# A change to a kernel

A Trainium2 kernel in raw Bass. Each change is traced through the code before it is run; then its result is given, and at the end why.

## The inputs

From the reference program:

~~~python
D_MODEL = 1024
BATCH = 1
SEQ = 128
DEPTH = 2
DEC_BATCH = 1
DEC_SEQ = 512
PAST_LEN = 128
GRID_W = 64
D_MIX = D_MODEL
SSD_WIDTH = D_MIX // 2
SSD_HEAD_DIM = 64
SSD_HEADS = SSD_WIDTH // SSD_HEAD_DIM
SSD_GROUPS = 2
SSD_STATE = 64
SSD_CONV = 5
SSD_CHUNK = 128
SSD_XBC = SSD_WIDTH + 2 * SSD_GROUPS * SSD_STATE
MLA_WIDTH = D_MIX - SSD_WIDTH
MLA_V_DIM = 64
MLA_HEADS = MLA_WIDTH // MLA_V_DIM
MLA_NOPE_DIM = 64
MLA_ROPE_DIM = 32
MLA_Q_RANK = 384
MLA_KV_RANK = 256
ROPE_THETA = 10000.0
Q_BLOCK = 128
D_FF = 2816
N_EXPERTS = 8
TOP_K = 2
D_FF_EXPERT = 1408
N_DENSE_LAYERS = (DEPTH + 1) // 2
N_MOE_LAYERS = DEPTH // 2
N_MOD = 6
EPS = 1e-6
IN_COLS = SSD_WIDTH + SSD_XBC + 2 * SSD_HEADS + MLA_Q_RANK + MLA_KV_RANK + MLA_ROPE_DIM
kernel_name = "hybrid_ssd_mla_prefix_diffusion_step"
~~~

The reference program's inputs, by name, type and shape:

~~~text
x_prompt: float32 [1, 128, 1024]
x_sample: float32 [1, 512, 1024]
cache_ckv: float32 [1, 2, 128, 256]
cache_krope: float32 [1, 2, 128, 32]
state_ssm: float32 [1, 2, 2, 8, 64, 64]
c: float32 [1, 1024]
c_ctx: float32 [1024]
w_mod: float32 [2, 1024, 6144]
b_mod: float32 [2, 6144]
norm_pre_mix: float32 [2, 1024]
norm_post_mix: float32 [2, 1024]
norm_pre_ffn: float32 [2, 1024]
norm_post_ffn: float32 [2, 1024]
w_in: float32 [2, 1024, 1968]
conv_w: float32 [2, 5, 768]
conv_b: float32 [2, 768]
dt_bias: float32 [2, 2, 8]
a_log: float32 [2, 2, 8]
d_skip: float32 [2, 8]
ssd_norm: float32 [2, 512]
q_norm: float32 [2, 384]
w_uq: float32 [2, 384, 768]
kv_norm: float32 [2, 256]
w_ukv: float32 [2, 256, 1024]
mla_norm: float32 [2, 512]
w_out: float32 [2, 1024, 1024]
ffn_w_gate: float32 [1, 1024, 2816]
ffn_w_up: float32 [1, 1024, 2816]
ffn_w_down: float32 [1, 2816, 1024]
moe_router: float32 [1, 1024, 8]
moe_w_gate: float32 [1, 8, 1024, 1408]
moe_w_up: float32 [1, 8, 1024, 1408]
moe_w_down: float32 [1, 8, 1408, 1024]
~~~

## The kernel

This version passes the check below. Parts that the changes do not touch are left out, as marked.

~~~python
from contextlib import ExitStack
import concourse.bass as bass
from concourse import mybir
F32 = mybir.dt.float32
F32R = mybir.dt.float32r
U32 = mybir.dt.uint32
ALU = mybir.AluOpType
ACT = mybir.ActivationFunctionType
AX_X = mybir.AxisListType.X
P = 128
D = 1024
KD = D // P
# ... lines 13 to 41 left out
class Signal:
    def __init__(self, nc, ctx, name):
        self.sem = ctx.enter_context(nc.semaphore(name))
# ... lines 45 to 49 left out
    def at(self, n):
        return self.sem, self.base + n
# ... lines 52 to 255 left out
def stage_pre_norm(p, l, which, hT, split=None, weights=None, clear=None):
    nc = p.nc
    dg, tr, ev, far_ev, hi_done, lo_done = (p.sig(n) for n in (
        "pn_diagonal", "pn_turned", "pn_evicted", "pn_far_out", "weights_hi", "weights_lo"))
    with ExitStack() as own:
        diagonal = p.sb(f"pn_diagonal{l}{which}", [P, 2, P], ctx=own)
        hf = p.sb(f"pn_h{l}{which}", [P, 2, KD, P], ctx=own) if split else None
        with nc.Block() as block:
# ... lines 264 to 275 left out
            def _(act):
                for b in range(TB):
                    s = SEQ_OF[b]
                    act.wait_ge(*tr.at(b + 1))
                    if split and b >= 2:
                        act.wait_ge(*lo_done.at(b - 1))
# ... lines 282 to 307 left out
            def _(dve):
# ... lines 309 to 312 left out
                def low(b):
                    dve.wait_ge(*hi_done.at(b + 1))
                    dve.tensor_tensor(of_block(split[1], b), hf[:, b % 2], of_block(split[0], b).bitcast(F32),
                                      ALU.subtract).then_inc(*lo_done.up())
                spread(0)
                spread(1)
                for b in range(TB):
                    s = SEQ_OF[b]
                    dve.wait_ge(*tr.at(b + 1))
                    if split and b >= 2:
                        dve.wait_ge(*lo_done.at(b - 1))
# ... lines 324 to 348 left out
class InWeights:
# ... lines 350 to 352 left out
    def __init__(self, p, l, raw_room, ctx):
# ... lines 354 to 358 left out
        self.landed, (self.hi_done, self.lo_done) = own[0:2], own[2:4]
# ... lines 360 to 364 left out
    def load(self, sp, i):
        lo, hi = self.PIECES[i]
        if i >= 2:
            sp.wait_ge(*self.lo_done.at(i - 1))
# ... lines 369 to 373 left out
    def split_lo(self, pool, i):
        pool.wait_ge(*self.hi_done.at(i + 1))
        pool.tensor_tensor(self.view(self.lo, i), self.view(self.raw, i), self.view(self.hi, i).bitcast(F32),
                           ALU.subtract).then_inc(*self.lo_done.up())
def stage_in_proj(p, l, w, h_hi, h_lo, t):
# ... lines 379 to 389 left out
    with ExitStack() as own:
# ... lines 391 to 394 left out
        with nc.Block() as block:
# ... lines 396 to 438 left out
            def _(pe):
                for g, (i, j, half) in enumerate(groups):
                    pe.wait_ge(*w.lo_done.at(i + 1))
# ... lines 442 to 1107 left out
def gate_rows(p, pe, l, which, gr_ps, gr_ev, first_bank=0):
# ... lines 1109 to 1113 left out
def stage_out_proj(p, l, t):
    nc, io = p.nc, p.io
    landed, small = [p.sig(f"weights_landed{i}") for i in range(2)], p.sig("wo_small")
    hi_done, lo_done, y_out = p.sig("weights_hi"), p.sig("weights_lo"), p.sig("yt_out")
# ... lines 1118 to 1123 left out
    with ExitStack() as own:
# ... lines 1125 to 1138 left out
        with nc.Block() as block:
            @block.sync
            def _(sp):
# ... lines 1142 to 1144 left out
                for i in range(4):
                    if i >= 2:
                        sp.wait_ge(*lo_done.at(i - 1))
# ... lines 1148 to 1150 left out
            def _(pool):
                pool.wait_ge(*landed[0].at(16))
                pool.tensor_copy(w_hi[:, 0], raw[:, 0]).then_inc(*hi_done.up())
                for i in range(4):
                    pool.wait_ge(*hi_done.at(i + 1))
                    pool.tensor_tensor(w_lo[:, i], raw[:, i % 2], w_hi[:, i].bitcast(F32),
                                       ALU.subtract).then_inc(*lo_done.up())
# ... lines 1158 to 1189 left out
            def _(pe):
# ... lines 1191 to 1202 left out
                for b in range(TB):
# ... lines 1204 to 1208 left out
                    for i in range(4):
                        pe.wait_ge(*lo_done.at(i + 1))
# ... lines 1211 to 1286 left out
        before = sb("before", [P, MAX_BLOCKS, NE])
# ... lines 1288 to 1320 left out
                        pe.wait_ge(*turned_act.at(b - 1))
                        pe.wait_ge(*turned_dve.at(b - 1))
                    for k in range(KD):
                        last = pe.transpose(p.psum[:, 4 + 2 * (b % 2) + k // 4, (k % 4) * P:(k % 4 + 1) * P],
                                            hT[:, k, b * P:(b + 1) * P], p.ident[:])
                    last.then_inc(*ht_ps.up())
                pe.wait_ge(*mask_ready.at(1))
                pe.wait_ge(*strict_ready.at(1))
                for b in range(TB + 1):
                    for j in range(min(b + 1, TB)):
                        last = pe.matmul(p.psum[:, 1, b * NE:(b + 1) * NE], strict[:] if j == b else p.ones[:],
                                         mask[:, j, :], start=(j == 0), stop=(j == min(b, TB - 1)))
                last.then_inc(*pos_ps.up())
            @block.scalar
            def _(act):
                for b in range(TB):
                    act.wait_ge(*ht_ps.at(b + 1))
                    act.activation(ht[:, b, 0:512], p.psum[:, 4 + 2 * (b % 2)], ACT.Copy).then_inc(*turned_act.up())
                act.wait_ge(*best.at(1))
                act.activation(e2[:], diff[:], ACT.Exp).then_inc(*e2_done.up())
            @block.vector
            def _(dve):
                link = chained(dve_c)
                dve.wait_ge(*lg_ps.at(1))
                link(dve, dve.tensor_copy(lg[:], p.psum[:, 0, 0:TB * NE].rearrange("p (b e) -> p b e", b=TB)))
                for b in range(TB):
                    link(dve, dve.max(top[:, b], lg[:, b]))
                    link(dve, dve.max_index(idx[:, b], top[:, b], lg[:, b]))
                link(dve, dve.tensor_copy(idf[:], idx[:]))
                dve.tensor_tensor(diff[:], top[:, :, 1], top[:, :, 0], ALU.subtract).then_inc(*best.up())
                dve.wait_ge(*iota_done.at(2))
                for n in range(2):
                    link(dve, dve.tensor_tensor(hit[:, n], insert_dim(iota[:], 1, TB),
                                                idf[:, :, n].to_broadcast([P, TB, NE]), ALU.is_equal))
                dve.tensor_tensor(mask[:], hit[:, 0], hit[:, 1], ALU.add).then_inc(*mask_ready.up())
                for b in range(TB):
                    dve.wait_ge(*ht_ps.at(b + 1))
                    dve.tensor_copy(ht[:, b, 512:D], p.psum[:, 5 + 2 * (b % 2)]).then_inc(*turned_dve.up())
                dve.wait_ge(*pos_ps.at(1))
                link(dve, dve.tensor_copy(cnt[:], p.psum[:, 1, TB * NE:(TB + 1) * NE]))
                link(dve, dve.tensor_scalar(nb[:], cnt[:], 0.5, None, ALU.is_gt))
                for j in range(1, (T + SL - 1) // SL):
                    link(dve, dve.tensor_scalar(part[:], cnt[:], j * SL + 0.5, None, ALU.is_gt))
                    link(dve, dve.tensor_tensor(nb[:], nb[:], part[:], ALU.add))
                link(dve, dve.tensor_tensor_scan(end[:], p.ones[:, 0:NE], nb[:], 0.0, ALU.mult, ALU.add))
                link(dve, dve.tensor_tensor(start[:], end[:], nb[:], ALU.subtract))
                link(dve, dve.tensor_scalar(start[:], start[:], float(SL), float(SL), ALU.mult, ALU.add))
                link(dve, dve.tensor_tensor(place[:], p.psum[:, 1, 0:TB * NE].rearrange("p (b e) -> p b e", b=TB),
                                            insert_dim(start[:], 1, TB), ALU.add))
                for n in range(2):
                    link(dve, dve.tensor_tensor(chosen[:, n], hit[:, n], place[:], ALU.mult))
                link(dve, dve.tensor_reduce(slot_f[:], chosen[:], AX_X, ALU.add))
                dve.tensor_copy(r["slot"][:], slot_f[:]).then_inc(*slots_ready.up())
                link(dve, dve.tensor_tensor(before[:], insert_dim(end[:], 1, MAX_BLOCKS),
                                            iota_b[:].to_broadcast([P, MAX_BLOCKS, NE]), ALU.is_le))
                link(dve, dve.tensor_reduce(eb[:], before[:], AX_X, ALU.add))
                link(dve, dve.tensor_scalar(eb[:], eb[:], float(NE - 1), None, ALU.min))
                link(dve, dve.tensor_tensor(fresh[:, 1:], eb[:, 1:], eb[:, 0:MAX_BLOCKS - 1], ALU.not_equal))
                link(dve, dve.memset(fresh[:, 0:1], 1.0))
                link(dve, dve.tensor_copy(r["table"][:, 0:MAX_BLOCKS], eb[0:1, :]))
                link(dve, dve.tensor_copy(r["table"][:, MAX_BLOCKS:2 * MAX_BLOCKS], fresh[0:1, :]))
                link(dve, dve.tensor_copy(r["table"][:, 2 * MAX_BLOCKS:2 * MAX_BLOCKS + 1], end[0:1, NE - 1:NE]))
                dve.wait_ge(*e2_done.at(1))
                share = r["share"]
                link(dve, dve.tensor_scalar(share[:, 0], e2[:], 1.0, None, ALU.add))
                link(dve, dve.reciprocal(share[:, 0], share[:, 0]))
                link(dve, dve.tensor_tensor(share[:, 1], e2[:], share[:, 0], ALU.mult))
    p.close_stage()
G_PIECES = 2 * FT
PIECES = G_PIECES + KD
SLOT = [i % 4 for i in range(G_PIECES)] + [2, 3, 0, 1, 2, 3, 2, 3]
PAIR = [i % 4 for i in range(G_PIECES)] + [2, 3, 0, 1, 2, 3, 2, 3]
def last_user(table, i):
    for j in range(i - 1, i - 1 - PIECES, -1):
        if table[j % PIECES] == table[i]:
            return j
GW = 256
GROUPS = [(c, min(c + GW, FE), D // (2 * (min(c + GW, FE) - c))) for c in range(0, FE, GW)]
NGR = len(GROUPS)
GROUP_PIECES = [(g, j) for g, (_, _, deep) in enumerate(GROUPS) for j in range(KD // deep)]
GROUP_LAST = [max(i for i, (of, _) in enumerate(GROUP_PIECES) if of == g) for g in range(NGR)]
# ... lines 1402 to 1408 stand in the diff
LANDINGS = [(0, 1), (1, 2), (2, 4), (4, 8), (8, 12), (12, 16), (16, 20), (20, 22), (22, 26), (26, SPLIT), (SPLIT, EXPERT_PIECES)]
LANDING_OF = [n for n, (lo, hi) in enumerate(LANDINGS) for _ in range(lo, hi)]
def stage_sparse_experts(p, l, r):
    nc, io = p.nc, p.io
    sem = p.sig
    N, WG = EXPERT_PIECES, NGR - SPLIT_GROUPS
    raw_in = [sem(f"ex_raw_in{first}_") for first, _ in LANDINGS]
    hi_done, lo_done, piece_done = sem("ex_hi_done"), sem("ex_lo_done"), sem("ex_piece_done")
    gate_act, hid, ht_done, hh_done, hl_done, whole_done = (sem(f"ex_{n}") for n in (
        "gate_act", "hid", "hid_turned", "hid_hi", "hid_lo", "hid_whole"))
# ... lines 1419 to 1425 stand in the diff
        own_raw = N - TB
        raw = sb("raw", [P, own_raw, D])
        wh, wl = sb("wh", [P, RING, D], F32R), sb("wl", [P, RING, D], F32R)
        he_hi, he_lo = sb("he_hi", [P, KD, SL], F32R), sb("he_lo", [P, KD, SL], F32R)
        hh, hl = sb("hh", [P, SPLIT_F, SL], F32R), sb("hl", [P, SPLIT_F, SL], F32R)
        whole = sb("whole", [P, WHOLE_F, SL])
        sg, hf = sb("sg", [P, GW]), sb("hf", [P, GW])
        xg, ysb = sb("xg", [P, D]), sb("ysb", [P, D])
        spare = sb("spare", [P, len(credit)])
        def raw_of(i):
            return raw[:, i] if i < own_raw else p.x[:, i - own_raw]
        def source(e, i):
            if i < GU:
                return io["moe_gate_up"][bass.ds(e, 1), i].rearrange("o p c -> p (o c)")
            f = i - GU
            return io["moe_w_down"][0, bass.ds(e, 1), f * P:(f + 1) * P, :].rearrange("o p c -> p (o c)")
        def slot_rows(first):
            return r["slots"][bass.ds(first, SL)]
        def n_blocks(eng):
            return eng.value_load(r["table"][0:1, 2 * MAX_BLOCKS:2 * MAX_BLOCKS + 1], min_val=1, max_val=MAX_BLOCKS)
        with nc.Block() as block:
            @block.sync
            def _(sp):
                sp.wait_ge(r["dispatched"], 16 * 2 * TB)
                sp.wait_ge(*zeroed.at(len(credit) + 1))
                n = n_blocks(sp)
                with sp.Fori(0, MAX_BLOCKS) as b:
                    with sp.If(b < n):
                        e = sp.value_load(r["table"][0:1, bass.ds(b, 1)], min_val=0, max_val=NE - 1)
                        fresh = sp.value_load(r["table"][0:1, bass.ds(b + MAX_BLOCKS, 1)], min_val=0, max_val=1)
                        sp.wait_ge(*x_turned.at(b + 1))
                        sp.dma_start(xg[:], slot_rows((b + 1) * SL)).then_inc(*x_in.up(16))
                        for i in range(N):
                            if i < SPLIT:
                                sp.wait_ge(*lo_done.at(b * SPLIT + i + 1))
                            else:
                                sp.wait_ge(*piece_done.at(b * N + i + 1))
                            sp.dma_start(raw_of(i), source(e, i), cond=fresh).then_inc(*raw_in[LANDING_OF[i]].up(16))
                sp.wait_ge(*x_turned.at(n + 1))
                sp.dma_start(xg[:], slot_rows((n + 1) * SL)).then_inc(*x_in.up(16))
            @block.scalar
            def _(act):
                def take_tokens():
                    for j in range(2):
                        act.activation(he_hi[:, 4 * j:4 * j + 4].rearrange("p k s -> p (k s)"),
                                       p.psum[:, 6 + j], ACT.Copy).then_inc(*he_hi_done.up(1))
                def take_outputs():
                    for half in range(2):
                        act.activation(ysb[:, half * 512:(half + 1) * 512], p.psum[:, half], ACT.Copy).then_inc(*y_out.up(1))
                act.wait_ge(*zeroed.at(len(credit) + 1))
                act.dma_start(r["slots"][0:SL], ysb[:]).then_inc(*y_stored.up(16))
                n = n_blocks(act)
                act.wait_ge(*x_turned.at(2))
                take_tokens()
                with act.Fori(0, MAX_BLOCKS) as b:
                    with act.If(b < n):
                        def gate(g):
                            lo, hi, _ = GROUPS[g]
                            act.wait_ge(*piece_done.at((b + 1) * N + GROUP_LAST[g] + 1))
                            act.wait_ge(*hid.at(b * NGR + g + 2))
                            act.activation(sg[:, 0:hi - lo], p.psum[:, 2 + g % 2, 0:hi - lo], ACT.Silu).then_inc(*gate_act.up(1))
                        def take_hidden(g):
                            lo, hi, _ = GROUPS[g]
                            src = p.psum[:, 4 + g % 2, 0:hi - lo].rearrange("p (f s) -> p f s", s=P)
                            act.wait_ge(*ht_done.at(b * NGR + g + 2))
                            if g < SPLIT_GROUPS:
                                act.activation(hh[:, lo // P:hi // P], src, ACT.Copy).then_inc(*hh_done.up(1))
                            else:
                                act.activation(whole[:, lo // P - SPLIT_F:hi // P - SPLIT_F], src,
                                               ACT.Copy).then_inc(*whole_done.up(1))
                        for i in range(SPLIT):
                            lo, hi = LANDINGS[LANDING_OF[i]]
                            act.wait_ge(*raw_in[LANDING_OF[i]].at(16 * (hi - lo) * (b + 1)))
                            act.wait_ge(*piece_done.at(b * N + (SPLIT + i - RING + 1 if i < RING else N + i - RING + 1)))
                            act.activation(wh[:, i % RING], raw_of(i), ACT.Copy).then_inc(*hi_done.up(1))
                            if i == RING - 1:
                                act.wait_ge(*piece_done.at((b + 1) * N))
                                act.wait_ge(*y_stored.at(16 * (b + 1)))
                                take_outputs()
                                act.wait_ge(*y_out.at(2 * (b + 1)))
                                act.dma_start(slot_rows(b * SL), ysb[:]).then_inc(*y_stored.up(16))
                            if i >= 7 and (i - 7) % 4 == 0 and (i - 7) // 4 < NGR - 1:
                                gate((i - 7) // 4)
                                if i > 7:
                                    take_hidden((i - 7) // 4 - 1)
                            if i == GU + 3:
                                gate(NGR - 1)
                                take_hidden(NGR - 2)
                        take_hidden(NGR - 1)
                        act.wait_ge(*x_turned.at(b + 3))
                        take_tokens()
                act.wait_ge(*piece_done.at((n + 1) * N))
                act.wait_ge(*y_stored.at(16 * (n + 1)))
                take_outputs()
                act.wait_ge(*y_out.at(2 * (n + 1)))
                act.dma_start(slot_rows(n * SL), ysb[:]).then_inc(r["y_last"], 16)
            @block.tensor
            def _(pe):
                def turn_tokens():
                    for k in range(KD):
                        last = pe.transpose(p.psum[:, 6 + k // 4, (k % 4) * P:(k % 4 + 1) * P],
                                            xg[:, k * P:(k + 1) * P], p.ident[:])
                    last.then_inc(*x_turned.up(1))
                n = n_blocks(pe)
                pe.wait_ge(*zeroed.at(len(credit) + 1))
                pe.wait_ge(*x_in.at(16))
                turn_tokens()
                with pe.Fori(0, MAX_BLOCKS) as b:
                    with pe.If(b < n):
# ... lines 1535 to 1544 stand in the diff
                            last.then_inc(*ht_done.up(1))
                        pe.wait_ge(*he_lo_done.at(2 * (b + 1)))
                        for i, (g, q) in enumerate(GROUP_PIECES):
                            lo, hi, deep = GROUPS[g]
                            width = 2 * (hi - lo)
                            pe.wait_ge(*lo_done.at((b + 1) * SPLIT + i + 1))
                            if q == 0:
                                pe.wait_ge(*hid.at(b * NGR + g + 1))
                            for j in range(deep):
                                k = q * deep + j
                                cols = slice(j * width, (j + 1) * width)
                                for m, (h, w) in enumerate(((he_hi, wh), (he_lo, wh), (he_hi, wl))):
                                    last = pe.matmul(p.psum[:, 2 + g % 2, 0:width], h[:, k], w[:, i % RING, cols],
                                                     start=(k == 0 and m == 0), stop=(k == KD - 1 and m == 2))
                            last.then_inc(*piece_done.up(1))
                            if k == KD - 1 and g >= 1:
                                turn_hidden(g - 1)
                        pe.wait_ge(*y_out.at(2 * (b + 1)))
                        for f in range(FT):
# ... lines 1564 to 1570 stand in the diff
                                pe.wait_ge(*whole_done.at((b + 1) * WG + (f - SPLIT_F) // 2 + 1))
                            for half in range(2):
                                cols = slice(half * 512, (half + 1) * 512)
                                if f < SPLIT_F:
                                    for m, (h, w) in enumerate(((hh, wh), (hl, wh), (hh, wl))):
                                        last = pe.matmul(p.psum[:, half], h[:, f], w[:, i % RING, cols],
                                                         start=(f == 0 and m == 0), stop=False)
                                else:
                                    last = pe.matmul(p.psum[:, half], whole[:, f - SPLIT_F], raw_of(i)[:, cols],
                                                     start=False, stop=(f == FT - 1))
                            last.then_inc(*piece_done.up(1))
                            if f == 3:
                                turn_hidden(NGR - 1)
                            if f == 5:
                                pe.wait_ge(*x_in.at(16 * (b + 2)))
                                turn_tokens()
            @block.vector
            def _(dve):
                def take_tokens(done):
                    for j in range(2):
                        dve.wait_ge(*he_hi_done.at(2 * done + j + 1))
                        part = slice(4 * j, 4 * j + 4)
                        dve.tensor_tensor(he_lo[:, part].rearrange("p k s -> p (k s)"), p.psum[:, 6 + j],
                                          he_hi[:, part].bitcast(F32).rearrange("p k s -> p (k s)"),
                                          ALU.subtract).then_inc(*he_lo_done.up(1))
                for j, (signal, count) in enumerate(credit.items()):
                    dve.memset(spare[:, j:j + 1], 0.0).then_inc(*signal.up(count))
                dve.memset(ysb[:], 0.0).then_inc(*zeroed.up(1))
                dve.engine_nop().then_inc(*zeroed.up(len(credit)))
                n = n_blocks(dve)
                take_tokens(0)
                with dve.Fori(0, MAX_BLOCKS) as b:
                    with dve.If(b < n):
                        def hidden(g):
                            lo, hi, _ = GROUPS[g]
                            w = hi - lo
                            dve.wait_ge(*gate_act.at(b * NGR + g + 1))
                            dve.wait_ge(*ht_done.at(b * NGR + g + 1))
                            dve.tensor_tensor(hf[:, 0:w], p.psum[:, 2 + g % 2, w:2 * w], sg[:, 0:w], ALU.mult).then_inc(*hid.up(1))
                        def low_hidden(g):
                            lo, hi, _ = GROUPS[g]
                            part = slice(lo // P, hi // P)
                            src = p.psum[:, 4 + g % 2, 0:hi - lo].rearrange("p (f s) -> p f s", s=P)
                            dve.wait_ge(*hh_done.at(b * SPLIT_GROUPS + g + 1))
                            dve.tensor_tensor(hl[:, part], src, hh[:, part].bitcast(F32), ALU.subtract).then_inc(*hl_done.up(1))
                        for i in range(SPLIT):
                            dve.wait_ge(*hi_done.at(b * SPLIT + i + 1))
                            dve.tensor_tensor(wl[:, i % RING], raw_of(i), wh[:, i % RING].bitcast(F32),
                                              ALU.subtract).then_inc(*lo_done.up(1))
                            if i >= 7 and (i - 7) % 4 == 0 and (i - 7) // 4 < NGR - 1:
                                g = (i - 7) // 4
                                hidden(g)
                                if g >= 1:
                                    low_hidden(g - 1)
                            if i == GU + 3:
                                hidden(NGR - 1)
                        take_tokens(b + 1)
    p.close_stage()
def stage_combine(p, l, r):
    nc, io = p.nc, p.io
    gr_ps, gr_ev, sq2, m2, r2, res, stored = (p.sig(n) for n in (
        "gate_ps", "gate_out", "out_squares", "out_mean", "out_root", "residual", "y_stored"))
    fetched = [p.sig(f"co_fetched{b}") for b in range(TB)]
    mixed, x_back = p.sig("co_mixed"), p.sig("co_x_back")
    dve_c = p.sig("dve_chain")
    with ExitStack() as own:
        def sb(name, shape):
            return p.sb(f"co_{name}{l}", shape, ctx=own)
        got = sb("got", [P, TB, 2, D])
        junk, rows, upd = sb("junk", [P, 512]), sb("rows", [P, 2, D]), sb("upd", [P, 2, D])
        stat2, rstd2 = sb("stat2", [P, TB, 2]), sb("rstd2", [P, TB])
        def mix(b):
            return got[:, b, 0].rearrange("p (a c) -> p a c", a=2)
        with nc.Block() as block:
            @block.gpsimd
            def _(pool):
                pool.wait_ge(r["y_last"], 16)
                for b in range(TB):
                    for j in range(2):
                        pool.indirect_dma_start(
                            out=got[:, b, j], out_offset=None, in_=r["slots"],
                            in_offset=bass.IndirectOffsetOnAxis(ap=r["slot"][:, j, b:b + 1], axis=0)
                            ).then_inc(*fetched[b].up(16))
            @block.sync
            def _(sp):
                sp.dma_start(p.x[:], r["kept_x"].rearrange("(b p) d -> p b d", p=P)).then_inc(*x_back.up(16))
                for b in range(TB):
                    sp.wait_ge(*res.at(b + 1))
                    out = io["y_sample"][0, b * P:(b + 1) * P] if b < LB else io["y_prompt"][0]
                    sp.dma_start(out, p.x[:, b]).then_inc(*stored.up(16))
                sp.wait_ge(*stored.at(16 * TB))
            @block.scalar
            def _(act):
                for b in range(TB):
                    act.wait_ge(*mixed.at(b + 1))
                    for half in range(2):
                        act.activation(junk[:], mix(b)[:, half], ACT.Square,
                                       accum_out=stat2[:, b, half:half + 1]).then_inc(*sq2.up())
                        act.wait_ge(*sq2.at(2 * b + half + 1))
                    act.wait_ge(*m2.at(b + 1))
                    act.activation(rstd2[:, b:b + 1], stat2[:, b, 0:1], ACT.Sqrt).then_inc(*r2.up())
            @block.tensor
            def _(pe):
                gate_rows(p, pe, l, 1, gr_ps, gr_ev)
            @block.vector
            def _(dve):
                link = chained(dve_c)
                def blend(b):
                    dve.wait_ge(*fetched[b].at(32))
                    link(dve, dve.tensor_scalar(got[:, b, 0], got[:, b, 0], r["share"][:, 0, b:b + 1], None, ALU.mult))
                    dve.scalar_tensor_tensor(out=got[:, b, 0], in0=got[:, b, 1], scalar=r["share"][:, 1, b:b + 1],
                                             in1=got[:, b, 0], op0=ALU.mult, op1=ALU.add).then_inc(*mixed.up())
                dve.wait_ge(*gr_ps.at(1))
                link(dve, dve.tensor_copy(rows[:].rearrange("p s (a c) -> p (s a) c", a=2), p.psum[:, 0:4]))
                blend(0)
                dve.wait_ge(*x_back.at(16))
                for b in range(TB):
                    if b + 1 < TB:
                        blend(b + 1)
                    take_residual(p, dve, link, b, mix(b), rows, upd, stat2, rstd2, sq2, m2, r2, res)
    p.close_stage()
def stage_dense(p, l, hi, lo, acc):
    nc, io = p.nc, p.io
    halves_ff = 2
    sem = lambda name: p.ctx.enter_context(nc.semaphore(f"{name}{l}"))
    raw_in = [sem(f"ex_raw_in{r}") for r in range(2)]
    hi_done, lo_done, piece_done, taken = sem("ex_hi_done"), sem("ex_lo_done"), sem("ex_piece_done"), sem("ex_taken")
    gate_act, hid_ready, chain, zeroed = sem("ex_gate_act"), sem("ex_hid"), sem("ex_dve"), sem("ex_zero")
    n_link = FT * 2
    with ExitStack() as own:
        def sb(name, shape, dt=F32):
            return p.sb(f"ex_{name}{l}", shape, dt, ctx=own)
        raw = sb("raw", [P, 2, FE])
        wh, wl = sb("wh", [P, 4, FE], F32R), sb("wl", [P, 4, FE], F32R)
        hh, hl = sb("hh", [P, FT, T], F32R), sb("hl", [P, FT, T], F32R)
        sg, hf = sb("sg", [P, T]), sb("hf", [P, T])
        def size(i):
            return D if i < G_PIECES else FE
        def source(e, i):
# ... lines 1710 to 1714 left out
        with nc.Block() as block:
            @block.sync
            def _(sp):
                with sp.Fori(0, halves_ff) as e:
                    for i in range(PIECES):
                        sp.wait_ge(lo_done, (e + 1) * PIECES + i - 1)
# ... lines 1721 to 1723 left out
            def _(act):
                with act.Fori(0, halves_ff) as e:
                    for i in range(PIECES):
                        act.wait_ge(raw_in[i % 2], e * (8 * PIECES) + 16 * (i // 2 + 1))
                        act.wait_ge(piece_done, (e + 1) * PIECES + last_user(SLOT, i) + 1)
                        act.activation(wh[:, SLOT[i], 0:size(i)], raw[:, i % 2, 0:size(i)], ACT.Copy).then_inc(hi_done, 1)
                        f = (i - 3) // 2
                        if i % 2 == 1 and 0 <= f < FT:
                            act.wait_ge(piece_done, (e + 1) * PIECES + 2 * f + 1)
# ... lines 1733 to 1737 left out
            def _(pool):
                with pool.Fori(0, halves_ff) as e:
                    for i in range(PIECES):
# ... lines 1741 to 1743 left out
                        ins.then_inc(lo_done, 1)
            @block.tensor
            def _(pe):
                pe.wait_ge(zeroed, 1)
                with pe.Fori(0, halves_ff) as e:
                    for i in range(PIECES):
                        pe.wait_ge(lo_done, (e + 1) * PIECES + i + 1)
# ... lines 1751 to 1762 left out
                        last.then_inc(piece_done, 1)
            @block.vector
            def _(dve):
                dve.memset(sg[:, 0:1], 0.0).then_inc(lo_done, PIECES)
                dve.memset(sg[:, 1:2], 0.0).then_inc(piece_done, PIECES)
                dve.memset(sg[:, 2:3], 0.0).then_inc(taken, PIECES)
                dve.engine_nop().then_inc(zeroed, 1)
                with dve.Fori(0, halves_ff) as e:
# ... lines 1771 to 1776 left out
                    for i in range(PIECES):
                        if i < G_PIECES and i % 2 == 0:
                            continue
                        dve.wait_ge(piece_done, (e + 1) * PIECES + i + 1)
# ... lines 1781 to 1944 left out
~~~

## The check

Each version is built for the chip and then run in the instruction-level simulator with its race detector on. The run must end, and the outputs must be finite and agree with the reference within bounds. A version can fail by a data race, a semaphore race, a deadlock, NaN or inf, wrong values, a read of memory that it has not written, or a refusal by the build. The simulator fills memory that was never written with NaN and refuses most reads of bytes that still belong to an earlier tile.

## Change 1, to the kernel above

~~~diff
--- before.py
+++ after.py
@@ -1402,7 +1402,7 @@
 GU = len(GROUP_PIECES)
 EXPERT_PIECES = GU + FT
 RING = 5
-WHOLE_F = 3
+WHOLE_F = 1
 SPLIT_F = FT - WHOLE_F
 SPLIT = GU + SPLIT_F
 SPLIT_GROUPS = SPLIT_F * P // GW
@@ -1419,7 +1419,7 @@
     zeroed = sem("ex_zero")
     x_in, x_turned, he_hi_done, he_lo_done = sem("ex_x_in"), sem("ex_x_turned"), sem("ex_he_hi"), sem("ex_he_lo")
     y_out, y_stored = sem("ex_y_out"), sem("ex_y_stored")
-    credit = {lo_done: SPLIT, piece_done: N, hid: 2, whole_done: WG, ht_done: 1, x_turned: 1}
+    credit = {lo_done: SPLIT, piece_done: N, hid: 2, hl_done: 1, whole_done: WG, ht_done: 1, x_turned: 1}
     with ExitStack() as own:
         def sb(name, shape, dt=F32):
             return p.sb(f"ex_{name}{l}", shape, dt, ctx=own)
@@ -1535,10 +1535,10 @@
                         def turn_hidden(g):
                             lo, hi, _ = GROUPS[g]
                             pe.wait_ge(*hid.at(b * NGR + g + 3))
-                            if g < 2:
-                                pe.wait_ge(*whole_done.at(b * WG + g + 1))
+                            if g == 1:
+                                pe.wait_ge(*whole_done.at(b * WG + 1))
                             else:
-                                pe.wait_ge(*hl_done.at(b * SPLIT_GROUPS + g - 1))
+                                pe.wait_ge(*hl_done.at(b * SPLIT_GROUPS + max(g - 1, 0) + 1))
                             for j in range((hi - lo) // P):
                                 last = pe.transpose(p.psum[:, 4 + g % 2, j * P:(j + 1) * P],
                                                     hf[:, j * P:(j + 1) * P], p.ident[:])
@@ -1564,7 +1564,7 @@
                             i = GU + f
                             if f < SPLIT_F:
                                 pe.wait_ge(*lo_done.at((b + 1) * SPLIT + i + 1))
-                                pe.wait_ge(*hl_done.at(b * SPLIT_GROUPS + f // 2 + 1))
+                                pe.wait_ge(*hl_done.at(b * SPLIT_GROUPS + f // 2 + 2))
                             else:
                                 lo, hi = LANDINGS[LANDING_OF[i]]
                                 pe.wait_ge(*raw_in[LANDING_OF[i]].at(16 * (hi - lo) * (b + 1)))
~~~

### Trace

1. The diff, hunk by hunk.
 - `WHOLE_F` goes 3 → 1. This moves `SPLIT_F`, `SPLIT`, `SPLIT_GROUPS`, `WG`, the last two landings, and the depths of `hh`, `hl` and `whole`.
 - `credit` gains `hl_done: 1` and so `spare` gains a column; `len(credit)` is 7.
 - `turn_hidden` changes its guards on PSUM banks 4 and 5.
 - The down projection's wait on `hl_done` goes from `+ 1` to `+ 2`.

2. Constants. FE = 1408 and FT = 11. Groups start at 0, 256, ..., 1280, so NGR = 6 and the last is 128 wide. `deep` is 2 for five groups and 4 for the last, giving GU = 5·4 + 2 = 22 and N = 33. Before: SPLIT_F 8, SPLIT 30, SPLIT_GROUPS 4, WG 2. After: SPLIT_F 10, SPLIT 32, SPLIT_GROUPS 5, WG 1. The landings end (22,26), (26,32), (32,33), with no empty range. With TB = 5, `own_raw` is 28, so pieces 28..32 lie in `p.x`.

3. Space: `hh` and `hl` gain 2·512 bytes each, `whole` loses 1024, and `spare` gains 4. Net growth is about 1 KiB. The total cannot be formed from the printed lines.

4. Does the start-up count agree? The ysb memset gives 1 and the nop gives `len(credit)`, so 8 in all; the waits ask for `len(credit) + 1` = 8. The extra memset writes its own column of `spare`. `hl_done` is already created in the `ex_` name tuple. This closes.

5. Guards of `turn_hidden`. At g=0, bank 4 was last read by group 4 of the block before, now a split group: the wait is `hl_done` 5b+1, which equals the credit plus five per block. At g=1, bank 5 held group 5: `whole_done` b+1 is right with credit 1. At g=2 the wait is 5b+2, meaning group 0 is lowered. At g=5 it is 5b+5, meaning group 3 is lowered. The arithmetic is right if the Vector queue really gives five increments per block.

6. Who produces those five? Scalar runs `take_hidden(0..3)` at i = 11, 15, 19, 23, `take_hidden(4)` at i = 25 = GU+3, and `take_hidden(5)` after the loop. Group 4 satisfies `g < SPLIT_GROUPS`, so it fills `hh[:, 8:10]` and raises `hh_done`. Group 5 goes to `whole[:, 0:1]`. Five increments of `hh_done` occur.

7. The Vector side: `hidden(g)` runs under `(i - 7) // 4 < NGR - 1`, so g = 0..4 at i = 7, 11, 15, 19, 23, and `low_hidden(g - 1)` covers 0, 1, 2, 3. At `if i == GU + 3:` only `hidden(NGR - 1)` is called, then `take_tokens(b + 1)` after the loop. Nothing calls `low_hidden(4)`. So `hl[:, 8:10]` is never written and `hl_done` rises by four per block.

8. Follow block 0 on TensorE. `turn_hidden(5)` at f=3 waits for `hl_done` 5 = credit 1 + four, and passes. At f=0 the wait is 2; at f=6 and f=7 it is 3+2 = 5, met. At f=8, `f < SPLIT_F` holds and the wait is 0·5 + 8//2 + 2 = 6. The value is 5. The only other source would be `low_hidden` in block 1 on Vector.

9. Can Vector reach block 1's `low_hidden(0)` and supply the sixth? It comes at i=11 there, after `hidden(0)` at i=7. That waits for `gate_act`, whose `gate(0)` needs `piece_done` at 2·33+4 = 70. TensorE has completed pieces 0..29, so `piece_done` is 33+30 = 63. Earlier still, Scalar at i=4 of block 1 waits for 33+32 = 65. So the sixth increment depends on TensorE passing f=8. The circle is closed at the first block; n is at least 1.

10. The ring: slot `i % RING`, with SPLIT now 32, not a multiple of 5. In block 1, i=0 waits for `piece_done` 33+28 = 61, i.e. pieces 0..27, yet slot 0 last held piece 30. Scalar may thus overwrite `wh[:, 0]` while Vector's split of piece 30 reads it, and before TensorE's matmul of piece 30. No printed wait puts Vector's i=30 before that write: `take_tokens` needs only the turn at f=5, and the reload needs only `lo_done` 33, which piece 0 gives. With SPLIT = 30, slot 0 last held piece 25 and the count fitted. This is a second fault, reachable before everything stops, but Vector's read normally comes early.

11. Weighing. The missing fifth lowering stops TensorE at f=8 of block 0 on every schedule. The ring reuse is an unordered pair that a detector might report before the stall is declared, so a data race is the runner-up. The forecast is a hang, with `hl_done` at 5 against a wait for 6.

Verdict before the run: it deadlocks (chance of passing: 2 in 100).

### Result

The version failed with a data race.

~~~text
RaceCondition: Single-core race (core 0)
WRITE(ex_wh1) without proper synchronization with prior op READ(ex_wh1) which is DVE instruction #1441, but this WRITE is only synchronized with DVE instructions through #1438.
Prior Instruction I-13949 : DVE TensorTensor wait:S[ssd_la_sb]>=R[DVE_tmp_13946] out=[dt.float32r@ex_wl1_set:[[5120, 128], [1, 1024]]] in=[dt.float32@x_set+2048:[[5120, 128], [1, 1024]], dt.float32@ex_wh1_set:[[5120, 128], [1, 1024]]] op=AluOpType.subtract  update:S[ssd_la_ps]++1
Current Instruction I-13014 : ACT Activation wait:S[ssd_a_exp]>=R[Activation_tmp_13011] out=[dt.float32r@ex_wh1_set:[[5120, 128], [1, 1024]]] in=[dt.float32@ex_raw1_set:[[28672, 128], [1, 1024]], 0, 1, 0] func=ActivationFunctionType.Copy  update:S[ssd_la_sb]++1
~~~

## Trying a fix

Step 10 found this fault: the ACT write of `ex_wh1` is piece 0 of a later block, and DVE #1441, reading `x_set+2048`, is piece 30's split; #1438 is piece 27's. Counts must follow each slot's true last piece. Step 7's missing `low_hidden(4)` is mended too.

~~~diff
--- before.py
+++ after.py
@@ -1497,5 +1497,5 @@
                             lo, hi = LANDINGS[LANDING_OF[i]]
                             act.wait_ge(*raw_in[LANDING_OF[i]].at(16 * (hi - lo) * (b + 1)))
-                            act.wait_ge(*piece_done.at(b * N + (SPLIT + i - RING + 1 if i < RING else N + i - RING + 1)))
+                            act.wait_ge(*piece_done.at(b * N + (SPLIT - (SPLIT - 1 - i) % RING if i < RING else N + i - RING + 1)))
                             act.activation(wh[:, i % RING], raw_of(i), ACT.Copy).then_inc(*hi_done.up(1))
                             if i == RING - 1:
@@ -1625,4 +1625,5 @@
                             if i == GU + 3:
                                 hidden(NGR - 1)
+                                low_hidden(SPLIT_GROUPS - 1)
                         take_tokens(b + 1)
     p.close_stage()
~~~

For i = 0..4 the waits become 33b plus 31, 32, 28, 29, 30, matching pieces 30, 31, 27, 28, 29; the credit of 33 covers block 0. `low_hidden(4)` brings `hl_done` to 6 for f=8. Its `hh_done` comes from `take_hidden(4)` at i=25, which needs nothing later from Vector, so no circle forms. No space is added. The remaining risk lies in left-out lines and the new landing of six pieces. Chance of passing: 88 in 100.

The patched version passed the check.

The pass confirms the two edits together; neither was run alone, and no chip run was made. The new counts name the last piece in each slot, so the patch cures the overwrite, and the added `low_hidden` supplies the fifth lowering. `WHOLE_F = 1` stays. On Scalar, pieces 2 to 4 of a later block come after the waits for pieces 30 and 31, although their own slots need only pieces 27 to 29.

## Why change 1 failed

The wrap-around count `SPLIT + i - RING + 1` names a slot's last piece only when `SPLIT` is a multiple of `RING`. The code's arithmetic decides this; 30 and 5 protected these lines before the change. A chip would be exposed too, since the Trainium skill's architecture page says engines synchronize only through semaphores: a late Vector read would subtract the wrong weights (not run).

The trace in hindsight. Step 11 ranked the pair that step 10 had found below the hang. Step 10's remark that "Vector's read normally comes early" does not make the report less likely. The detector's message speaks of synchronization, not of timing.

The trace's own numbers showed that the write is issued before all the engines stop. With TensorE held at f=8, `piece_done` is 63, which is above the 61 that Scalar needs for i=0. `act.wait_ge(*x_turned.at(b + 3))` is met by the turn at f=5, so Scalar enters block 1 and writes slot 0.

Step 9's count of 65 at i=4 is right, but Scalar stops one piece sooner: at i=3 the wait is already 33 + 31 = 64, above 63.

The hang of steps 7 to 9 follows from the printed code, but the first run ended before showing it.

To carry over. When a constant changes the number of pieces passing through a ring each iteration, check that the count is still a multiple of the ring size wherever a wrap-around wait assumes it, or compute each slot's last piece in the wait. When a race and a hang are both found, compute whether both racing accesses are issued before the engines stall.
